# Two-layer Macaron trunk with a convolution block and latent attention

A Trainium2 kernel in Tile, and a series of changes to it. Each change is traced through the code, then its result is given.

The kernel keeps 256 rows of width 1024 in the two `h` tiles and passes them through half-step FFN, convolution block and half-step FFN, then half-step FFN, latent attention, half-step FFN and a final norm. Weights stream through `raw` on the sync queue and are split by ScalarE and VectorE into `hi` and `lo` F32R tiles, so each product with such a weight is three matmuls accumulated in PSUM. In `conv_in` the 31 taps of the eight channel blocks are divided among VectorE, GpSimd with ScalarE, and TensorE, the last through diagonal matrices that `diagonals()` builds beforehand in a pool of their own. PSUM banks come from tags `A`, `B` and `C` with 4, 3 and 1 slots, and SBUF tiles from pools whose tags fix the slots. Tile derives semaphore waits from the reads and writes of the tiles and from the release of their slots.

## The inputs

The reference program's inputs, by name, type and shape:

~~~text
x: float32 [1, 256, 1024]
positions: int32 [1, 256]
ffn_norm1: float32 [2, 1024]
ffn1_w1: float32 [2, 1024, 2816]
ffn1_w3: float32 [2, 1024, 2816]
ffn1_w2: float32 [2, 2816, 1024]
mix_norm: float32 [2, 1024]
ffn_norm2: float32 [2, 1024]
ffn2_w1: float32 [2, 1024, 2816]
ffn2_w3: float32 [2, 1024, 2816]
ffn2_w2: float32 [2, 2816, 1024]
conv_w_pw1: float32 [1, 1024, 2048]
conv_w_dw: float32 [1, 31, 1024]
conv_norm: float32 [1, 1024]
conv_w_pw2: float32 [1, 1024, 1024]
mla_w_a: float32 [1, 1024, 832]
mla_q_norm: float32 [1, 512]
mla_kv_norm: float32 [1, 256]
mla_w_uq: float32 [1, 512, 8, 192]
mla_w_ukv: float32 [1, 256, 8, 256]
mla_w_o: float32 [1, 1024, 1024]
final_norm: float32 [1024]
~~~

## The kernel

This version passes the check below.

~~~python
import math
from contextlib import ExitStack
import numpy as np
import concourse.bass as bass
import concourse.tile as tile
from concourse import mybir
from concourse.masks import make_identity
from concourse._compat import with_exitstack
F32 = mybir.dt.float32
F32R = mybir.dt.float32r
BF16 = mybir.dt.bfloat16
I32 = mybir.dt.int32
AF = mybir.ActivationFunctionType
ALU = mybir.AluOpType
AX = mybir.AxisListType
P = 128
D = 1024
S = 256
NT = S // P
KT = D // P
DFF = 2816
NF = DFF // P
HB = 2048
CHUNK = 64
TAPS = 31
PAD = TAPS - 1
H = 8
NOPE = 128
ROPE = 64
VH = 128
QL = 512
KVL = 256
THETA = 10000.0
EPS = 1e-6
RAW_BUFS = 3
W_BUFS = 4
WARM = 20
WARM_MS = 8
WARM_Z = 10
PIECES = 2
BEHIND = 6
CONV_CHUNKS = ((0, 1), (2, 3), (4, 5), (6, 7))
CONV_DVE = (((0, 0, 31), (2, 0, 31)), ((5, 0, 8), (7, 11, 31)))
CONV_POOL = ((1, 0, 31), (3, 0, 31), (5, 8, 31))
CONV_PE = ((4, 0, 31), (6, 0, 31), (7, 0, 11))
CONV_ORDER = (0, 2, 1, 4, 3, 6, 5, 7)
SCALE = float((NOPE + ROPE) ** -0.5)
GCOL = {}
_n = 0
for _name, _w in (("ffn1_0", 8), ("ffn1_1", 8), ("mix_0", 8), ("mix_1", 8), ("ffn2_0", 8),
                  ("ffn2_1", 8), ("conv", 8), ("q", 4), ("kv", 2)):
    GCOL[_name] = _n
    _n += _w
NG = _n
def _parts(x, n, bits):
    out = []
    for _ in range(n):
        e = math.frexp(x)[1] - bits
        p = math.floor(x * 2.0 ** -e) * 2.0 ** e
        out.append(p)
        x -= p
    return out + [x]
@with_exitstack
def trunk(ctx: ExitStack, tc: tile.TileContext, x, pos, invf, gains, gfin, wdw,
          f1w13, f1w2, f2w13, f2w2, cw1, cw2, wa, wuq, wukv, wo, out):
    nc = tc.nc
    const = ctx.enter_context(tc.tile_pool(name="const", bufs=1))
    rawp = ctx.enter_context(tc.tile_pool(name="raw", bufs=RAW_BUFS))
    wp = ctx.enter_context(tc.tile_pool(name="w", bufs=W_BUFS))
    xp = ctx.enter_context(tc.tile_pool(name="x", bufs=1))
    tmp = ctx.enter_context(tc.tile_pool(name="tmp", bufs=2))
    small = ctx.enter_context(tc.tile_pool(name="small", bufs=4))
    ps = ctx.enter_context(tc.tile_pool(name="ps", bufs=1, space=bass.MemoryType.PSUM))
    n_uid = [0]
    def uid(s):
        n_uid[0] += 1
        return f"{s}_{n_uid[0]}"
    BANKS = {"A": 4, "B": 3, "C": 1}
    def bank(tag, name):
        return ps.tile([P, 512], F32, tag=tag, name=uid(name), bufs=BANKS[tag])
    blocks = []
    for i in range(2):
        for w13, w2 in ((f1w13, f1w2), (f2w13, f2w2)):
            for cc_ in range(6):
                for m in range(2):
                    blocks += [w13[i, m, 2 * cc_ + a_] for a_ in range(2 if cc_ < 5 else 1)]
            blocks += [w2[i, a_] for a_ in range(NF // 2)]
            if w13 is f1w13:
                if i == 0:
                    blocks += [cw1[a_] for a_ in range(8)] + [cw2[a_] for a_ in range(KT // 2)]
                else:
                    blocks += [wa[0], wa[1], wa[2][:, :1280], wa[3][:, :1280]]
                    blocks += [wuq[2], wuq[0], wukv[0], wukv[1], wuq[1]]
                    blocks += [wo[a_] for a_ in range(H // 2)]
    loaded = []
    n_used = [0]
    ahead_of = {}
    def order(ins, first):
        tc.add_manual_dep(ins.ins, first.name, mybir.DependencyInfo(
            mybir.DependencyClass.NoSync, mybir.DependencyReason.DATA), reason="order")
    def behind(ins):
        for first in ahead_of.get(ins.ins.engine, [])[-BEHIND:]:
            order(ins, first)
    def load(src, pieces=1, dmas=1):
        n = src.shape[-1]
        raw = rawp.tile([P, HB], F32, tag="raw", name=uid("raw"))
        hi = wp.tile([P, HB], F32R, tag="hi", name=uid("hi"))
        lo = wp.tile([P, HB], F32R, tag="lo", name=uid("lo"))
        if dmas == 1:
            nc.sync.dma_start(raw[:, :n], src)
        for i in range(pieces):
            c = slice(i * n // pieces, (i + 1) * n // pieces)
            if dmas > 1:
                nc.sync.dma_start(raw[:, c], src[:, c])
            behind(nc.scalar.copy(hi[:, c], raw[:, c]))
            behind(nc.vector.tensor_sub(lo[:, c], raw[:, c], hi[:, c].bitcast(F32)))
        return hi, lo
    def urgent(f):
        def g(*args, **kw):
            traced = nc.cur_bb.bb.instructions
            n = len(traced)
            with tc.high_priority():
                r = f(*args, **kw)
            last = {ins.engine: ins for ins in traced[n:]}
            for engine, ins in last.items():
                ahead_of.setdefault(engine, []).append(ins)
            return r
        return g
    def load_ahead(ahead=W_BUFS - 2):
        while len(loaded) < min(len(blocks), n_used[0] + ahead):
            loaded.append(load(blocks[len(loaded)], *((4, 4) if len(loaded) < 2 else (PIECES, 1))))
    def weights(n=1, more=True):
        out = []
        for _ in range(n):
            n_used[0] += 1
            if more:
                load_ahead()
            else:
                load_ahead(0)
            out.append(loaded[n_used[0] - 1])
        return out
    G = const.tile([P, NG], F32, name="G")
    nc.sync.dma_start(G, gains)
    h = [const.tile([P, D], F32, name=f"h{tb}") for tb in range(NT)]
    ident = const.tile([P, P], F32, name="ident")
    make_identity(nc, ident)
    neghalf = const.tile([P, 1], F32, name="neghalf")
    nc.gpsimd.memset(neghalf, -0.5)
    nc.scalar.activation(const.tile([P, 1], F32, name="silu"), neghalf, AF.Silu)
    still = const.tile([P, 256], BF16, name="still")
    nc.vector.memset(still, 0.0)
    def keep_warm(n, tag="C", after=None):
        b = bank(tag, "warm")
        for _ in range(n):
            mm = nc.tensor.matmul(b[:, :256], still[:, :P], still, start=True, stop=True)
            if after is not None:
                order(mm, after.ins)
    keep_warm(WARM)
    def mm3(o, ah, al, bh, bl, start, stop):
        nc.tensor.matmul(o, ah, bl, start=start, stop=False)
        nc.tensor.matmul(o, ah, bh, start=False, stop=False)
        nc.tensor.matmul(o, al, bh, start=False, stop=stop)
    def tbs(tb):
        return slice(tb * P, (tb + 1) * P)
    def rstd(src, n, name, scale_in=1.0):
        nh = n // 2
        ss = small.tile([P, 2], F32, tag="ss", name=uid("ss"))
        for i in range(2):
            junk = tmp.tile([P, 512], F32, tag="s", name=uid("junk"))
            nc.scalar.activation(junk[:, :nh], src[:, i * nh:(i + 1) * nh], AF.Square, scale=scale_in,
                                 accum_out=ss[:, i:i + 1])
        ms = small.tile([P, 2], F32, tag="ms", name=uid("ms"))
        nc.gpsimd.tensor_tensor(ms[:, 0:1], ss[:, 0:1], ss[:, 1:2], op=ALU.add)
        nc.gpsimd.tensor_scalar(ms[:, 1:2], ms[:, 0:1], 1.0 / n, EPS, op0=ALU.mult, op1=ALU.add)
        r = small.tile([P, 1], F32, tag="r", name=uid(name))
        nc.gpsimd.tensor_tensor(r, ms[:, 1:2], neghalf, op=ALU.pow)
        return r
    def transposed(src, q, n):
        b = bank("B", "tp")
        for j in range(n):
            nc.tensor.transpose(b[:, j * P:(j + 1) * P], src[:, (q + j) * P:(q + j + 1) * P], ident)
        return b
    @urgent
    def split_rows(src, q, n, gcol, dh, dl, tb):
        b = transposed(src, q, n)
        for j in range(n):
            k = q + j
            g = G[:, gcol + k:gcol + k + 1]
            nc.scalar.activation(dh[:, k, tbs(tb)], b[:, j * P:(j + 1) * P], AF.Copy, scale=g)
        for j in range(n):
            k = q + j
            g = G[:, gcol + k:gcol + k + 1]
            nc.vector.scalar_tensor_tensor(dl[:, k, tbs(tb)], b[:, j * P:(j + 1) * P], g,
                                           dh[:, k, tbs(tb)].bitcast(F32), op0=ALU.mult, op1=ALU.subtract)
    class Norm:
        def __init__(self, gname, half=False):
            self.col = GCOL[gname]
            self.half = half
            self.whole = False
            self.xh = xp.tile([P, KT, S], F32R, tag="Xh", name=uid("Xh"))
            self.xl = xp.tile([P, KT, S], F32R, tag="Xl", name=uid("Xl"))
            self.r = [None] * NT
            self.rh = [None] * NT
        def part(self, tb, q):
            split_rows(h[tb], 4 * q, 4, self.col, self.xh, self.xl, tb)
        @urgent
        def rms(self, tb):
            self.r[tb] = rstd(h[tb], D, "R")
            if self.half:
                r = small.tile([P, 1], F32, tag="rh", name=uid("rh"))
                nc.gpsimd.tensor_scalar(r, self.r[tb], 0.5, None, op0=ALU.mult)
                self.rh[tb] = r
        def early(self, i):
            if i == 1:
                self.part(0, 0)
            elif i == 2:
                self.part(0, 1)
                self.rms(0)
            elif i == 3:
                self.part(1, 0)
        def late(self):
            if not self.whole:
                self.part(1, 1)
                self.rms(1)
    class Final:
        def __init__(self, act):
            self.act = act
            self.gf = act.tile([P, D], F32, tag="gf", name="gf")
            nc.sync.dma_start(self.gf, gfin.partition_broadcast(P))
        def rows(self, tb):
            r = rstd(h[tb], D, "R")
            y = []
            for d in range(2):
                c = slice(d * 512, d * 512 + 512)
                t = self.act.tile([P, 512], F32, tag="hg", name=uid("hg"), bufs=4)
                nc.vector.tensor_mul(t, h[tb][:, c], self.gf[:, c])
                y.append(t)
            for d in range(2):
                c = slice(d * 512, d * 512 + 512)
                if d == 0:
                    nc.vector.tensor_scalar(y[d], y[d], r, None, op0=ALU.mult)
                else:
                    nc.scalar.activation(y[d], y[d], AF.Copy, scale=r)
                (nc.sync, nc.scalar)[d].dma_start(out[tbs(tb), c], y[d])
        def early(self, i):
            if i >= 2:
                self.rows(i - 2)
    class Rows:
        def __init__(self, zh, zl, nk):
            self.zh, self.zl, self.nk = zh, zl, nk
            self.o = {(tb, d): bank("A", "o") for tb in range(NT) for d in range(2)}
        def mm(self, part, i, tb, d):
            hi, lo = part
            for j in range(2):
                f = 2 * i + j
                c = slice(j * D + d * 512, j * D + d * 512 + 512)
                mm3(self.o[tb, d], self.zh[:, f, tbs(tb)], self.zl[:, f, tbs(tb)], hi[:, c], lo[:, c],
                    f == 0, f == self.nk - 1)
        def block(self, i):
            part, = weights()
            for tb in range(NT):
                for d in range(2):
                    self.mm(part, i, tb, d)
        def finish(self, rh, make_next, act):
            nb = self.nk // 2
            parts = weights(2)
            @urgent
            def add(tb, d):
                c = slice(d * 512, d * 512 + 512)
                if rh is None:
                    nc.vector.tensor_add(h[tb][:, c], self.o[tb, d], h[tb][:, c])
                else:
                    nc.vector.scalar_tensor_tensor(h[tb][:, c], self.o[tb, d], rh[tb], h[tb][:, c],
                                                   op0=ALU.mult, op1=ALU.add)
            nxt = None
            for i, (tb, d) in enumerate((tb, d) for tb in range(NT) for d in range(2)):
                for a, part in enumerate(parts):
                    self.mm(part, nb - 2 + a, tb, d)
                c = slice(d * 512, d * 512 + 512)
                add(tb, d)
                if nxt is None:
                    nxt = make_next(act)
                nxt.early(i)
            return nxt
    def ffn(X, make_next):
        with tc.tile_pool(name=uid("ffn"), bufs=1) as act:
            return ffn_in(act, X, make_next)
    def ffn_in(act, X, make_next):
        Gh = act.tile([P, NF, S], F32R, tag="Gh", name=uid("Gh"))
        Gl = act.tile([P, NF, S], F32R, tag="Gl", name=uid("Gl"))
        pend = []
        def flush():
            for c, tb, w, g in pend:
                b = transposed(g, 0, w // P)
                f = slice(4 * c, 4 * c + w // P)
                bv = b[:, :w].rearrange("p (j t) -> p j t", t=P)
                nc.scalar.copy(Gh[:, f, tbs(tb)], bv)
                nc.vector.tensor_sub(Gl[:, f, tbs(tb)], bv, Gh[:, f, tbs(tb)].bitcast(F32))
            pend.clear()
        for c in range(6):
            w = 512 if c < 5 else 256
            kn = HB // w
            u = {}
            for m in range(2):
                parts = weights(KT // kn, X.whole or c > 0 or m > 0)
                for tb in range(NT):
                    u[m, tb] = bank("A", "u")
                order = [(k, tb) for k in range(KT) for tb in range(NT)]
                if not (X.whole and c == 0 and m == 0):
                    order.sort(key=lambda t: (t[0] // kn, t[1]))
                if not X.whole and c == 0 and m == 0:
                    order.sort(key=lambda t: t[1])
                for i, (k, tb) in enumerate(order):
                    hi, lo = parts[k // kn]
                    j = k % kn
                    mm3(u[m, tb][:, :w], X.xh[:, k, tbs(tb)], X.xl[:, k, tbs(tb)], hi[:, j * w:(j + 1) * w],
                        lo[:, j * w:(j + 1) * w], k == 0, k == KT - 1)
                    if c == 0 and m == 0 and i == KT - 1:
                        X.late()
                        load_ahead()
                    if m == 0 and i == kn - 1:
                        flush()
            for tb in range(NT):
                s = tmp.tile([P, 512], F32, tag="s", name=uid("s"))
                nc.scalar.activation(s[:, :w], u[0, tb][:, :w], AF.Silu, scale=X.r[tb])
                g = tmp.tile([P, 512], F32, tag="g", name=uid("g"))
                nc.vector.tensor_mul(g[:, :w], s[:, :w], u[1, tb][:, :w])
                pend.append((c, tb, w, g))
        o = Rows(Gh, Gl, NF)
        for i in range(NF // 2 - 2):
            o.block(i)
            if i == 0:
                flush()
        return o.finish(X.rh, make_next, act)
    def conv(X, make_next):
        with tc.tile_pool(name="conv", bufs=1) as act:
            return conv_in(act, X, make_next)
    def conv_in(act, X, make_next):
        ones = const.tile([P, P], F32, name="ones")
        nc.gpsimd.memset(ones, 1.0)
        V = act.tile([P, KT, PAD + S], F32, tag="V", name="V")
        nc.gpsimd.memset(V[:, :, :PAD], 0.0)
        Y = act.tile([P, KT, S], F32, tag="Y", name="Y")
        acc = [bank(t, "acc") for t in "CB"]
        for b in acc:
            nc.vector.memset(b, 0.0)
        pend = []
        @urgent
        def flush():
            ks, tb, v = pend.pop(0)
            n = len(ks)
            b = transposed(v, 0, n)
            nc.scalar.copy(V[:, ks[0]:ks[0] + n, PAD + tb * P:PAD + (tb + 1) * P],
                           b[:, :n * P].rearrange("p (j t) -> p j t", t=P))
        @urgent
        def glu(u, n, tb):
            sg = tmp.tile([P, 512], F32, tag="s", name=uid("sg"))
            nc.scalar.activation(sg[:, :n], u[:, n:2 * n], AF.Sigmoid, scale=X.r[tb])
            v = tmp.tile([P, 512], F32, tag="g", name=uid("v"))
            nc.vector.scalar_tensor_tensor(v[:, :n], u[:, :n], X.r[tb], sg[:, :n], op0=ALU.mult, op1=ALU.mult)
            return v
        for i, ks in enumerate(CONV_CHUNKS):
            n = len(ks) * P
            w = 2 * n
            kn = HB // w
            parts = weights(len(ks), i > 0)
            u = [bank("A", "u") for _ in range(NT)]
            for tb in range(NT):
                for k in range(KT):
                    hi, lo = parts[k // kn]
                    j = k % kn
                    mm3(u[tb][:, :w], X.xh[:, k, tbs(tb)], X.xl[:, k, tbs(tb)], hi[:, j * w:(j + 1) * w],
                        lo[:, j * w:(j + 1) * w], k == 0, k == KT - 1)
                    if k == 3 and pend:
                        flush()
                if i == 0 and tb == 0:
                    X.late()
                    load_ahead()
                pend.append((ks, tb, glu(u[tb], n, tb)))
        part = {}
        def taps_dve(group):
            for i, (k, j0, j1) in enumerate(group):
                c = slice(i * S, (i + 1) * S)
                out = Y[:, k, :]
                for j in range(j0, j1):
                    v, w = V[:, k, j:j + S], dw[:, k, j:j + 1]
                    y = acc[(j - j0) % 2][:, c]
                    if j - j0 < 2:
                        nc.vector.tensor_scalar(y, v, w, None, op0=ALU.mult)
                    else:
                        nc.vector.scalar_tensor_tensor(out if j == j1 - 1 else y, v, w, y,
                                                       op0=ALU.mult, op1=ALU.add)
                nc.vector.tensor_add(out, acc[(j1 - j0) % 2][:, c], out)
        def taps_pool(k, j0, j1):
            y = Y[:, k, :]
            if j1 - j0 < TAPS:
                y = act.tile([P, S], F32, name=uid("part"))
                part[k] = y
            for j in range(j0, j1):
                v, w = V[:, k, j:j + S], dw[:, k, j:j + 1]
                if j == j0:
                    nc.scalar.activation(y, v, AF.Copy, scale=w)
                else:
                    p = act.tile([P, S], F32, tag="prod", name=uid("prod"), bufs=6)
                    nc.scalar.activation(p, v, AF.Copy, scale=w)
                    nc.gpsimd.tensor_tensor(y, y, p, op=ALU.add)
        def taps_pe(k, j0, j1):
            b = bank("A", "y")
            for j in range(j0, j1):
                nc.tensor.matmul(b[:, :S], diag[k][:, j - j0, :], V[:, k, j:j + S], start=(j == j0),
                                 stop=(j == j1 - 1))
            return b[:, :S]
        def whole(k, j0, j1):
            y = taps_pe(k, j0, j1)
            if j1 - j0 < TAPS:
                nc.vector.tensor_add(Y[:, k, :], y, Y[:, k, :])
            else:
                nc.scalar.copy(Y[:, k, :], y)
        load_ahead(W_BUFS)
        while len(pend) > 1:
            flush()
        taps_dve(CONV_DVE[0])
        for item in CONV_POOL:
            taps_pool(*item)
        whole(*CONV_PE[0])
        flush()
        taps_dve(CONV_DVE[1])
        for k, p in part.items():
            nc.vector.tensor_add(Y[:, k, :], p, Y[:, k, :])
        msb = None
        for i, k in enumerate(CONV_ORDER):
            for item in CONV_PE[1:]:
                if item[0] == k:
                    whole(*item)
            if msb is None:
                msb = [bank(t, "ms") for t in "CB"]
            sq = act.tile([P, S], F32, tag="sq", name=uid("sq"), bufs=2)
            nc.scalar.activation(sq, Y[:, k, :], AF.Square)
            for tb in range(NT):
                last = nc.tensor.matmul(msb[tb][:, :1], sq[:, tbs(tb)], ones[:, :1], start=(i == 0),
                                        stop=(i == KT - 1))
        nc.scalar.activation(small.tile([P, 1], F32, tag="silu", name="silu2"), sq[:, :1], AF.Silu)
        keep_warm(WARM_MS, "A", last)
        ms = small.tile([P, NT], F32, tag="msc", name="msc")
        for tb in range(NT):
            nc.vector.tensor_scalar(ms[:, tb:tb + 1], msb[tb][:, :1], 1.0 / D, EPS, op0=ALU.mult, op1=ALU.add)
        rc = small.tile([P, NT], F32, tag="rc", name="rc")
        nc.gpsimd.tensor_tensor(rc, ms, neghalf.to_broadcast([P, NT]), op=ALU.pow)
        rb = bank("C", "rb")
        for tb in range(NT):
            dg = act.tile([P, P], F32, tag="dg", name=uid("dg"), bufs=2)
            nc.vector.tensor_scalar(dg, ident, rc[:, tb:tb + 1], None, op0=ALU.mult)
            last = nc.tensor.matmul(rb[:, tbs(tb)], ones, dg, start=True, stop=True)
        keep_warm(WARM_Z, "A", last)
        Z = act.tile([P, 2 * KT, S], F32R, tag="Z", name="Z")
        Zh, Zl = Z[:, :KT, :], Z[:, KT:, :]
        for k in range(KT):
            z = act.tile([P, S], F32, tag="prod", name=uid("z"), bufs=6)
            nc.vector.tensor_mul(z, Y[:, k, :], rb[:, :S])
            g = G[:, GCOL["conv"] + k:GCOL["conv"] + k + 1]
            nc.scalar.activation(Zh[:, k, :], z, AF.Silu, scale=g)
            z2 = act.tile([P, S], F32, tag="prod", name=uid("z2"), bufs=6)
            nc.scalar.activation(z2, z, AF.Silu, scale=g)
            nc.vector.tensor_sub(Zl[:, k, :], z2, Zh[:, k, :].bitcast(F32))
        o = Rows(Zh, Zl, KT)
        for i in range(KT // 2 - 2):
            o.block(i)
        return o.finish(None, make_next, act)
    def rope_tables():
        pi = const.tile([P, NT], I32, name="pi")
        nc.sync.dma_start(pi, pos)
        fr = const.tile([P, 32], F32, name="fr")
        nc.sync.dma_start(fr, invf)
        pf = const.tile([P, NT], F32, name="pf")
        nc.vector.tensor_copy(pf, pi)
        ang = const.tile([P, NT, 32], F32, name="ang")
        for tb in range(NT):
            nc.vector.tensor_scalar(ang[:, tb, :], fr, pf[:, tb:tb + 1], None, op0=ALU.mult)
        a = ang.rearrange("p t f -> p (t f)")
        shape = [P, NT * 32]
        magic = 1.5 * 2.0 ** 23
        k = const.tile(shape, F32, name="turns")
        nc.vector.tensor_scalar(k, a, 1.0 / (2 * math.pi), magic, op0=ALU.mult, op1=ALU.add)
        nc.vector.tensor_scalar(k, k, -magic, None, op0=ALU.add)
        kh = const.tile(shape, F32, name="turns_h")
        nc.vector.tensor_scalar(kh, k, 1.0 / 2048, magic, op0=ALU.mult, op1=ALU.add)
        nc.vector.tensor_scalar(kh, kh, -magic, 2048.0, op0=ALU.add, op1=ALU.mult)
        kl = const.tile(shape, F32, name="turns_l")
        nc.vector.tensor_sub(kl, k, kh)
        r = const.tile(shape, F32, name="red")
        nc.vector.tensor_copy(r, a)
        for p in _parts(2 * math.pi, 3, 12):
            for kk in (kh, kl):
                nc.vector.scalar_tensor_tensor(r, kk, -p, r, op0=ALU.mult, op1=ALU.add)
        lim = 3.1415925
        nc.vector.tensor_scalar(r, r, -lim, lim, op0=ALU.max, op1=ALU.min)
        ra = const.tile(shape, F32, name="red_abs")
        nc.vector.tensor_scalar(ra, r, -1.0, None, op0=ALU.mult)
        nc.vector.tensor_max(ra, ra, r)
        nc.vector.tensor_scalar(ra, ra, -1.0, math.pi / 2, op0=ALU.mult, op1=ALU.add)
        cc = const.tile([P, NT, 2, 32], F32, name="cc")
        sn = const.tile([P, NT, 2, 32], F32, name="sn")
        r3 = r.rearrange("p (t f) -> p t f", f=32)
        ra3 = ra.rearrange("p (t f) -> p t f", f=32)
        for i in range(2):
            nc.scalar.activation(cc[:, :, i, :], ra3, AF.Sin)
        nc.scalar.activation(sn[:, :, 0, :], r3, AF.Sin, scale=-1.0)
        nc.scalar.activation(sn[:, :, 1, :], r3, AF.Sin)
        return cc, sn
    def rope(dst, src, n, cc, sn, tb):
        w = n * 64
        t1 = tmp.tile([P, 512], F32, tag="s", name=uid("rp1"))
        t2 = tmp.tile([P, 512], F32, tag="g", name=uid("rp2"))
        a = t1[:, :w].rearrange("p (n i f) -> p n i f", i=2, f=32)
        b = t2[:, :w].rearrange("p (n i f) -> p n i f", i=2, f=32)
        full = [P, n, 2, 32]
        nc.vector.tensor_tensor(a, src, cc[:, tb, :, :].unsqueeze(1).to_broadcast(full), op=ALU.mult)
        for i in range(2):
            nc.vector.tensor_tensor(b[:, :, i, :], src[:, :, 1 - i, :],
                                    sn[:, tb, i, :].unsqueeze(1).to_broadcast([P, n, 32]), op=ALU.mult)
        nc.vector.tensor_add(dst, t1[:, :w], t2[:, :w])
    def mla(X, make_next, cc, sn):
        with tc.tile_pool(name="mla", bufs=1) as act:
            return mla_in(act, X, make_next, cc, sn)
    def mla_in(act, X, make_next, cc, sn):
        R = X.r
        CQ = act.tile([P, H, S], F32R, tag="CQ", name="CQ")
        CQh, CQl = CQ[:, :4, :], CQ[:, 4:, :]
        CKh = act.tile([P, 2, S], F32R, tag="CKh", name="CKh")
        CKl = act.tile([P, 2, S], F32R, tag="CKl", name="CKl")
        KR = act.tile([P, S], F32, tag="KR", name="KR")
        mq = const.tile([P, P], BF16, name="mq")
        nc.gpsimd.memset(mq, 0.0)
        nc.gpsimd.memset(mq[0:1, :CHUNK], 1.0)
        mk = const.tile([P, CHUNK], BF16, name="mk")
        nc.gpsimd.memset(mk, 0.0)
        nc.gpsimd.memset(mk[0:1, :], -1e30)
        def low(parts, w, tb):
            u = bank("A", "a")
            for a in range(2):
                hi, lo = parts[a]
                for j in range(4):
                    k = 4 * a + j
                    mm3(u[:, :w], X.xh[:, k, tbs(tb)], X.xl[:, k, tbs(tb)], hi[:, j * w:(j + 1) * w],
                        lo[:, j * w:(j + 1) * w], k == 0, k == KT - 1)
            return u
        @urgent
        def normed(u, n, tb):
            r2 = rstd(u[:, :n], n, "r2", scale_in=R[tb])
            rr = small.tile([P, 1], F32, tag="rr", name=uid("rr"))
            nc.gpsimd.tensor_tensor(rr, r2, R[tb], op=ALU.mult)
            cn = act.tile([P, n], F32, tag=f"cn{n}", name=uid("cn"), bufs=2)
            nc.vector.tensor_scalar(cn, u[:, :n], rr, None, op0=ALU.mult)
            return cn
        def key_rope(u, tb):
            kx = act.tile([P, 64], F32, tag="kx", name=uid("kx"), bufs=2)
            nc.vector.tensor_scalar(kx, u[:, KVL:KVL + ROPE], R[tb], None, op0=ALU.mult)
            kd = act.tile([P, 2, 64], F32, tag="kd", name=uid("kd"), bufs=2)
            for i in range(2):
                rope(kd[:, i, :], kx.rearrange("p (n i f) -> p n i f", n=1, i=2), 1, cc, sn, tb)
            return kd.rearrange("p i f -> p (i f)")
        parts = weights(2, False)
        cq, ck, kd = [], [], []
        for tb in range(NT):
            u = low(parts, QL, tb)
            if tb == 0:
                X.late()
                load_ahead()
            cq.append(normed(u, QL, tb))
        parts = weights(2)
        for tb in range(NT):
            u = low(parts, KVL + ROPE, tb)
            ck.append(normed(u, KVL, tb))
            kd.append(key_rope(u, tb))
            split_rows(cq[tb], 0, 4, GCOL["q"], CQh, CQl, tb)
        QR = act.tile([P, 4, S], F32, tag="QR", name="QR")
        KN = xp.tile([P, H, S], F32, tag="Xh", name="KN")
        QN = xp.tile([P, H, S], F32, tag="Xl", name="QN")
        VV = act.tile([P, NT, H * VH], F32, tag="VV", name="VV")
        def nope(part, dst, nk, ch, cl, width, h0, heads):
            hi, lo = part
            for i in range(heads[0], heads[1], 2):
                b = bank("A", "nope")
                for e in range(2):
                    for k in range(nk):
                        c = slice(k * width + (i + e) * P, k * width + (i + e + 1) * P)
                        mm3(b[:, e * S:(e + 1) * S], hi[:, c], lo[:, c], ch[:, k, :], cl[:, k, :],
                            k == 0, k == nk - 1)
                nc.scalar.copy(dst[:, h0 + i:h0 + i + 2, :], b.rearrange("p (e t) -> p e t", t=S))
        (hi, lo), = weights()
        qr = []
        for tb in range(NT):
            u = bank("A", "qr")
            for k in range(4):
                mm3(u, CQh[:, k, tbs(tb)], CQl[:, k, tbs(tb)], hi[:, k * 512:(k + 1) * 512],
                    lo[:, k * 512:(k + 1) * 512], k == 0, k == 3)
            if tb == 0:
                for t in range(NT):
                    split_rows(ck[t], 0, 2, GCOL["kv"], CKh, CKl, t)
            q = act.tile([P, 512], F32, tag="cn512", name=uid("qrope"), bufs=2)
            rope(q, u.rearrange("p (n i f) -> p n i f", i=2, f=32), H, cc, sn, tb)
            qr.append(q)
        part, = weights()
        nope(part, QN, 4, CQh, CQl, 512, 0, (0, 4))
        for t in range(NT):
            b = transposed(kd[t], 0, 1)
            nc.scalar.copy(KR[:, tbs(t)], b[:, :P])
        for tb in range(NT):
            b = transposed(qr[tb], 0, 4)
            nc.scalar.copy(QR[:, :, tbs(tb)], b.rearrange("p (j t) -> p j t", t=P))
        kpart, = weights()
        nope(kpart, KN, 2, CKh, CKl, D, 0, (0, H))
        (hi, lo), = weights()
        for tb in range(NT):
            for d in range(2):
                b = bank("A", "v")
                for k in range(2):
                    c = slice(k * D + d * 512, k * D + d * 512 + 512)
                    mm3(b, CKh[:, k, tbs(tb)], CKl[:, k, tbs(tb)], hi[:, c], lo[:, c], k == 0, k == 1)
                nc.scalar.copy(VV[:, tb, d * 512:(d + 1) * 512], b)
        Oh = act.tile([P, H, S], F32R, tag="Oh", name="Oh")
        Ol = act.tile([P, H, S], F32R, tag="CQ", name="Ol")
        def scores(hd):
            half = slice(64 * (hd % 2), 64 * (hd % 2) + 64)
            b = bank("B", "sc")
            sc = {0: b[:, :P], 1: b[:, P:P + S]}
            for qb in range(NT):
                n = (qb + 1) * P
                nc.tensor.matmul(sc[qb], QN[:, hd, tbs(qb)], KN[:, hd, :n], start=True, stop=False)
                nc.tensor.matmul(sc[qb], QR[half, hd // 2, tbs(qb)], KR[half, :n], start=False, stop=False)
                nc.tensor.matmul(sc[qb][:, n - CHUNK:n], mq, mk, start=False, stop=True)
            return softmax(sc)
        @urgent
        def softmax(sc):
            nm = small.tile([P, NT], F32, tag="nm", name=uid("nm"))
            sm = small.tile([P, NT], F32, tag="sm", name=uid("sm"))
            pr = act.tile([P, 3 * P], F32, tag="pr", name=uid("pr"), bufs=3)
            pn = {0: pr[:, :P], 1: pr[:, P:]}
            for qb in range(NT):
                nc.vector.reduce_max(nm[:, qb:qb + 1], sc[qb], axis=AX.X)
            nc.vector.tensor_scalar(nm, nm, -SCALE, None, op0=ALU.mult)
            for qb in range(NT):
                nc.scalar.activation(pn[qb], sc[qb], AF.Exp, scale=SCALE, bias=nm[:, qb:qb + 1],
                                     accum_out=sm[:, qb:qb + 1])
            nc.vector.reciprocal(sm, sm)
            for qb in range(NT):
                nc.vector.tensor_scalar(pn[qb], pn[qb], sm[:, qb:qb + 1], None, op0=ALU.mult)
            return pr
        def probs(pr):
            b = transposed(pr, 0, 3)
            pt = act.tile([P, 3 * P], F32, tag="ptT", name=uid("ptT"), bufs=2)
            nc.scalar.copy(pt, b[:, :3 * P])
            return pt
        def values(hd, pt):
            b = bank("C", "pv")
            nc.tensor.matmul(b[:, :S], VV[:, 0, hd * VH:(hd + 1) * VH], pt[:, :S], start=True, stop=False)
            nc.tensor.matmul(b[:, P:S], VV[:, 1, hd * VH:(hd + 1) * VH], pt[:, S:], start=False, stop=True)
            nc.scalar.copy(Oh[:, hd, :], b[:, :S])
            nc.vector.tensor_sub(Ol[:, hd, :], b[:, :S], Oh[:, hd, :].bitcast(F32))
        pr, pt = {}, {}
        pr[0] = scores(0)
        part, = weights()
        nope(part, QN, 4, CQh, CQl, 512, 4, (0, 2))
        pr[1] = scores(1)
        nope(part, QN, 4, CQh, CQl, 512, 4, (2, 4))
        o = Rows(Oh, Ol, H)
        for i in range(2, H + 3):
            if i < H:
                pr[i] = scores(i)
            if i - 2 < H:
                pt[i - 2] = probs(pr[i - 2])
            if i - 3 in pt:
                values(i - 3, pt[i - 3])
            if i in (6, 8):
                o.block((i - 6) // 2)
        return o.finish(None, make_next, act)
    dw = const.tile([P, KT, TAPS], F32, name="dw")
    diag = {}
    apart = ExitStack()
    dpool = apart.enter_context(tc.tile_pool(name="diag", bufs=1))
    def diagonals():
        nc.sync.dma_start(dw, wdw)
        for k, j0, j1 in CONV_PE:
            diag[k] = dpool.tile([P, j1 - j0, P], F32, name=f"diag{k}")
            for j in range(j0, j1, 4):
                n = min(4, j1 - j)
                nc.gpsimd.tensor_tensor(diag[k][:, j - j0:j - j0 + n, :],
                                        ident.unsqueeze(1).to_broadcast([P, n, P]),
                                        dw[:, k, j:j + n].unsqueeze(2).to_broadcast([P, n, P]), op=ALU.mult)
    X = Norm("ffn1_0", half=True)
    for q in range(2):
        for tb in range(NT):
            c = slice(q * 512, q * 512 + 512)
            nc.sync.dma_start(h[tb][:, c], x[tbs(tb), c])
            X.part(tb, q)
        ahead_of.clear()
        load_ahead(q + 1)
    for tb in range(NT):
        X.rms(tb)
    ahead_of.clear()
    X.whole = True
    diagonals()
    X = ffn(X, lambda act: Norm("mix_0"))
    X = conv(X, lambda act: Norm("ffn2_0", half=True))
    apart.close()
    X = ffn(X, lambda act: Norm("ffn1_1", half=True))
    X = ffn(X, lambda act: Norm("mix_1"))
    cc, sn = rope_tables()
    X = mla(X, lambda act: Norm("ffn2_1", half=True), cc, sn)
    ffn(X, Final)
def _layout(x, positions, ffn_norm1, ffn1_w1, ffn1_w3, ffn1_w2, mix_norm, ffn_norm2,
            ffn2_w1, ffn2_w3, ffn2_w2, conv_w_pw1, conv_w_dw, conv_norm, conv_w_pw2,
            mla_w_a, mla_q_norm, mla_kv_norm, mla_w_uq, mla_w_ukv, mla_w_o, final_norm):
    c = np.ascontiguousarray
    def cols(w, width):
        k, n = w.shape
        return c(w.reshape(k // P, P, n // width, width).transpose(2, 1, 0, 3)).reshape(n // width, P, -1)
    def up(w):
        a = cols(w[:, :2560], 512).reshape(5, P, 2, HB).transpose(0, 2, 1, 3).reshape(10, P, HB)
        b = cols(w[:, 2560:], 256)
        return np.concatenate([a, b])
    def rows(w):
        k, n = w.shape
        return c(w.reshape(k // (2 * P), 2, P, n).transpose(0, 2, 1, 3)).reshape(k // (2 * P), P, 2 * n)
    def halves(w):
        k, n = w.shape
        return c(w.reshape(2, k // (2 * P), P, n).transpose(0, 2, 1, 3)).reshape(2, P, -1)
    g = lambda v: v.reshape(-1, P).T
    gains = c(np.concatenate([g(ffn_norm1[0]), g(ffn_norm1[1]), g(mix_norm[0]), g(mix_norm[1]),
                              g(ffn_norm2[0]), g(ffn_norm2[1]), g(conv_norm[0]), g(mla_q_norm[0]),
                              g(mla_kv_norm[0])], axis=1))
    cw1 = []
    for ks in CONV_CHUNKS:
        n = len(ks)
        w = conv_w_pw1[0].reshape(KT, P, 2, KT, P)[:, :, :, ks[0]:ks[0] + n, :]
        cw1.append(w.reshape(n, KT // n, P, 2 * n * P).transpose(0, 2, 1, 3).reshape(n, P, HB))
    wa = mla_w_a[0]
    waq = halves(wa[:, :QL])
    wak = halves(wa[:, QL:])
    wak = np.concatenate([wak, np.zeros((2, P, HB - wak.shape[2]), wak.dtype)], axis=2)
    uq = mla_w_uq[0]
    uqn = cols(c(uq[:, :, :NOPE]).reshape(QL, H * NOPE), 512)
    uqr = cols(c(uq[:, :, NOPE:]).reshape(QL, H * ROPE), 512)
    ukv = mla_w_ukv[0]
    ukv2 = [cols(c(ukv[:, :, s]).reshape(KVL, D), D) for s in (slice(0, NOPE), slice(NOPE, None))]
    invf = (THETA ** (-2.0 * np.arange(ROPE // 2) / ROPE)).astype(np.float32)
    return {
        "x": c(x[0]),
        "pos": c(positions[0].reshape(NT, P).T),
        "invf": c(np.broadcast_to(invf, (P, ROPE // 2))),
        "gains": gains,
        "gfin": c(final_norm),
        "wdw": c(conv_w_dw[0].reshape(TAPS, KT, P).transpose(2, 1, 0)),
        "f1w13": np.stack([np.stack([up(ffn1_w1[i]), up(ffn1_w3[i])]) for i in range(2)]),
        "f1w2": np.stack([rows(ffn1_w2[i]) for i in range(2)]),
        "f2w13": np.stack([np.stack([up(ffn2_w1[i]), up(ffn2_w3[i])]) for i in range(2)]),
        "f2w2": np.stack([rows(ffn2_w2[i]) for i in range(2)]),
        "cw1": np.concatenate(cw1),
        "cw2": rows(conv_w_pw2[0]),
        "wa": np.concatenate([waq, wak]),
        "wuq": np.concatenate([uqn, uqr]),
        "wukv": np.concatenate(ukv2),
        "wo": rows(mla_w_o[0]),
    }
def build(shapes):
    import concourse.bacc as _bacc
    nc = _bacc.Bacc("TRN2", target_bir_lowering=False, num_devices=1)
    args = [nc.dram_tensor(f"in_{n}", s, mybir.dt.from_np(np.dtype(d)), kind="ExternalInput").ap()
            for n, s, d in shapes]
    out = nc.dram_tensor("out", (S, D), F32, kind="ExternalOutput").ap()
    with tile.TileContext(nc, schedule_with_timeline_sim=True) as tc:
        trunk(tc, *args, out)
    return nc
def kernel(**inputs):
    from concourse.bass_utils import run_bass_kernel_spmd as _run
    arrays = _layout(**{k: np.asarray(v) for k, v in inputs.items()})
    nc = build([(n, a.shape, a.dtype) for n, a in arrays.items()])
    r = _run(nc, [{f"in_{n}": a for n, a in arrays.items()}], core_ids=[0])
    return r.results[0]["out"].reshape(1, S, D)
~~~

## The check

Each version is built for the chip and then run in the instruction-level simulator with its race detector on. The run must end, and the outputs must be finite and agree with the reference within bounds. A version can fail by a data race (a PSUM bank conflict among them), a semaphore race, a deadlock, NaN or inf, wrong values, a read of memory that it has not written, or a refusal by the build. The simulator fills memory that was never written with NaN and refuses most reads of bytes that still belong to an earlier tile. Tile gives a tile its slot at its first write; tiles of one tag take their slots in the order in which the code first writes them, while other ready work may be reordered; a deadlock over slots is found when the kernel is built.

## Change 1, to the kernel above

~~~diff
--- before.py
+++ after.py
@@ -336,22 +336,34 @@
         with tc.tile_pool(name="conv", bufs=1) as act:
             return conv_in(act, X, make_next)
     def conv_in(act, X, make_next):
+        dw = const.tile([P, KT, TAPS], F32, name="dw")
+        nc.sync.dma_start(dw, wdw)
         ones = const.tile([P, P], F32, name="ones")
         nc.gpsimd.memset(ones, 1.0)
         V = act.tile([P, KT, PAD + S], F32, tag="V", name="V")
         nc.gpsimd.memset(V[:, :, :PAD], 0.0)
         Y = act.tile([P, KT, S], F32, tag="Y", name="Y")
-        acc = [bank(t, "acc") for t in "CB"]
-        for b in acc:
-            nc.vector.memset(b, 0.0)
+        diag = {}
+        nd = 0
+        for k, j0, j1 in CONV_PE:
+            n = j1 - j0
+            diag[k] = act.tile([P, 32 if n == TAPS else n, P], F32, tag=f"diag{nd}", name=uid("diag"))
+            nd += 1
+        def diagonals(i):
+            k, j0, j1 = CONV_PE[i]
+            for j in range(j0, j1, 4):
+                n = min(4, j1 - j)
+                behind(nc.gpsimd.tensor_tensor(diag[k][:, j - j0:j - j0 + n, :],
+                                               ident.unsqueeze(1).to_broadcast([P, n, P]),
+                                               dw[:, k, j:j + n].unsqueeze(2).to_broadcast([P, n, P]), op=ALU.mult))
         pend = []
-        @urgent
         def flush():
-            ks, tb, v = pend.pop(0)
-            n = len(ks)
-            b = transposed(v, 0, n)
-            nc.scalar.copy(V[:, ks[0]:ks[0] + n, PAD + tb * P:PAD + (tb + 1) * P],
-                           b[:, :n * P].rearrange("p (j t) -> p j t", t=P))
+            for ks, tb, v in pend:
+                n = len(ks)
+                b = transposed(v, 0, n)
+                nc.scalar.copy(V[:, ks[0]:ks[0] + n, PAD + tb * P:PAD + (tb + 1) * P],
+                               b[:, :n * P].rearrange("p (j t) -> p j t", t=P))
+            pend.clear()
         @urgent
         def glu(u, n, tb):
             sg = tmp.tile([P, 512], F32, tag="s", name=uid("sg"))
@@ -379,18 +391,19 @@
                 pend.append((ks, tb, glu(u[tb], n, tb)))
         part = {}
         def taps_dve(group):
+            banks = [bank(t, "acc") for t in "CB"]
             for i, (k, j0, j1) in enumerate(group):
                 c = slice(i * S, (i + 1) * S)
                 out = Y[:, k, :]
                 for j in range(j0, j1):
                     v, w = V[:, k, j:j + S], dw[:, k, j:j + 1]
-                    y = acc[(j - j0) % 2][:, c]
+                    acc = banks[(j - j0) % 2][:, c]
                     if j - j0 < 2:
-                        nc.vector.tensor_scalar(y, v, w, None, op0=ALU.mult)
+                        nc.vector.tensor_scalar(acc, v, w, None, op0=ALU.mult)
                     else:
-                        nc.vector.scalar_tensor_tensor(out if j == j1 - 1 else y, v, w, y,
+                        nc.vector.scalar_tensor_tensor(out if j == j1 - 1 else acc, v, w, acc,
                                                        op0=ALU.mult, op1=ALU.add)
-                nc.vector.tensor_add(out, acc[(j1 - j0) % 2][:, c], out)
+                nc.vector.tensor_add(out, banks[(j1 - j0) % 2][:, c], out)
         def taps_pool(k, j0, j1):
             y = Y[:, k, :]
             if j1 - j0 < TAPS:
@@ -403,7 +416,7 @@
                 else:
                     p = act.tile([P, S], F32, tag="prod", name=uid("prod"), bufs=6)
                     nc.scalar.activation(p, v, AF.Copy, scale=w)
-                    nc.gpsimd.tensor_tensor(y, y, p, op=ALU.add)
+                    nc.gpsimd.tensor_tensor(y[k], y[k], p, op=ALU.add)
         def taps_pe(k, j0, j1):
             b = bank("A", "y")
             for j in range(j0, j1):
~~~

The change loads `dw` and allocates `diag` inside `conv_in`, adds a local `diagonals(i)`, makes `flush` drain all of `pend`, takes accumulator banks per `taps_dve` call, and indexes the `taps_pool` accumulator as `y[k]`. Two things are to be checked: whether every local `diag[k]` tile is written before `taps_pe` reads it, and whether `y[k]` names the same `[P, S]` region as `p`.

The loop over `CONV_PE` makes inner tiles for channels 4, 6 and 7, and `taps_pe` reads `diag[k]` by that inner name. The call `diagonals()` stands in `trunk`, outside `conv_in`, so it runs the outer function and fills the outer `diag`. The inner tiles reach `taps_pe` unwritten. Their 37.5 KiB also bring the `conv` pool from 42.9 to 80.4 KiB, while the other pools already hold 163.6 of SBUF's 208 KiB. Both are faults, but neither is met first.

`taps_pool(*item)` is traced before `whole(*CONV_PE[0])` and before the `conv` pool closes. Its first item is `(1, 0, 31)`, where `y = Y[:, k, :]` is already the `[128, 256]` region of channel 1. At `j = 1` the index in `y[k]` acts on the leading axis, the partitions, and leaves one axis of 256. The Trainium skill's page "SBUF — State Buffer" states that an operand's partitions come from its dim 0 alone. The `tensor_tensor` therefore pairs 256 partitions with the 128 of `p`, and the build stops there.

Verdict: the build refuses it.

Result: the version was refused by the build.

~~~text
AssertionError: tensor_tensor partition size mismatch: AP[0] has 256 partitions, AP[2] has 128 partitions
  line 717, in trunk: X = conv(X, lambda act: Norm("ffn2_0", half=True))
  line 337, in conv: return conv_in(act, X, make_next)
  line 437, in conv_in: taps_pool(*item)
  line 419, in taps_pool: nc.gpsimd.tensor_tensor(y[k], y[k], p, op=ALU.add)
~~~

## Change 2, to the kernel above

~~~diff
--- before.py
+++ after.py
@@ -336,14 +336,13 @@
         with tc.tile_pool(name="conv", bufs=1) as act:
             return conv_in(act, X, make_next)
     def conv_in(act, X, make_next):
+        dw = const.tile([P, KT, TAPS], F32, name="dw")
+        nc.sync.dma_start(dw, wdw)
         ones = const.tile([P, P], F32, name="ones")
         nc.gpsimd.memset(ones, 1.0)
         V = act.tile([P, KT, PAD + S], F32, tag="V", name="V")
         nc.gpsimd.memset(V[:, :, :PAD], 0.0)
         Y = act.tile([P, KT, S], F32, tag="Y", name="Y")
-        acc = [bank(t, "acc") for t in "CB"]
-        for b in acc:
-            nc.vector.memset(b, 0.0)
         pend = []
         @urgent
         def flush():
@@ -379,23 +378,27 @@
                 pend.append((ks, tb, glu(u[tb], n, tb)))
         part = {}
         def taps_dve(group):
+            banks = [bank(t, "acc") for t in "CB"]
             for i, (k, j0, j1) in enumerate(group):
                 c = slice(i * S, (i + 1) * S)
                 out = Y[:, k, :]
+                if j1 - j0 < TAPS:
+                    out = act.tile([P, S], F32, name=uid("part"))
+                    part.setdefault(k, []).append(out)
                 for j in range(j0, j1):
                     v, w = V[:, k, j:j + S], dw[:, k, j:j + 1]
-                    y = acc[(j - j0) % 2][:, c]
+                    acc = banks[(j - j0) % 2][:, c]
                     if j - j0 < 2:
-                        nc.vector.tensor_scalar(y, v, w, None, op0=ALU.mult)
+                        nc.vector.tensor_scalar(acc, v, w, None, op0=ALU.mult)
                     else:
-                        nc.vector.scalar_tensor_tensor(out if j == j1 - 1 else y, v, w, y,
+                        nc.vector.scalar_tensor_tensor(out if j == j1 - 1 else acc, v, w, acc,
                                                        op0=ALU.mult, op1=ALU.add)
-                nc.vector.tensor_add(out, acc[(j1 - j0) % 2][:, c], out)
+                nc.vector.tensor_add(out, banks[(j1 - j0) % 2][:, c], out)
         def taps_pool(k, j0, j1):
             y = Y[:, k, :]
             if j1 - j0 < TAPS:
                 y = act.tile([P, S], F32, name=uid("part"))
-                part[k] = y
+                part.setdefault(k, []).append(y)
             for j in range(j0, j1):
                 v, w = V[:, k, j:j + S], dw[:, k, j:j + 1]
                 if j == j0:
@@ -410,10 +413,11 @@
                 nc.tensor.matmul(b[:, :S], diag[k][:, j - j0, :], V[:, k, j:j + S], start=(j == j0),
                                  stop=(j == j1 - 1))
             return b[:, :S]
-        def whole(k, j0, j1):
-            y = taps_pe(k, j0, j1)
-            if j1 - j0 < TAPS:
-                nc.vector.tensor_add(Y[:, k, :], y, Y[:, k, :])
+        def whole(k, y):
+            if k in part:
+                for p in part[k]:
+                    nc.vector.tensor_add(Y[:, k, :], y, p)
+                    y = Y[:, k, :]
             else:
                 nc.scalar.copy(Y[:, k, :], y)
         load_ahead(W_BUFS)
@@ -422,16 +426,17 @@
         taps_dve(CONV_DVE[0])
         for item in CONV_POOL:
             taps_pool(*item)
-        whole(*CONV_PE[0])
+        whole(CONV_PE[0][0], taps_pe(*CONV_PE[0]))
         flush()
         taps_dve(CONV_DVE[1])
-        for k, p in part.items():
-            nc.vector.tensor_add(Y[:, k, :], p, Y[:, k, :])
+        for k in sorted(set(part) - {k for k, _, _ in CONV_PE}):
+            nc.vector.tensor_add(Y[:, k, :], part[k][0], part[k][1])
+        last_y = {}
         msb = None
         for i, k in enumerate(CONV_ORDER):
             for item in CONV_PE[1:]:
                 if item[0] == k:
-                    whole(*item)
+                    whole(k, taps_pe(*item))
             if msb is None:
                 msb = [bank(t, "ms") for t in "CB"]
             sq = act.tile([P, S], F32, tag="sq", name=uid("sq"), bufs=2)
~~~

The change loads a second `dw` inside `conv_in`, takes accumulator banks per `taps_dve` call, and keeps partial tap sums in lists under `part`. Two things are to be checked: whether the inner `dw` takes its place in `const` only after every reader of the outer `dw` is done, and whether `Y[:, 5, :]` and `Y[:, 7, :]` each receive every tap range exactly once.

The pool `const` has one buffer per tag, so the inner `dw` takes the slot of the outer one. The outer tile is read by the 8 + 8 + 3 `tensor_tensor` calls of `diagonals()`, traced before `conv`, and none needs the inner tile. The inner `dma_start` waits for them, so this place holds.

For channel 5, taps 8 to 30 and 0 to 7 are `part[5][0]` and `part[5][1]`, joined by one add. For channel 7, `whole` adds taps 0 to 10 to the part with 11 to 30. Each range counts once.

Space decides. The Trainium skill's page "SBUF — State Buffer" gives 224 KiB less 16 of descriptor scratch. `raw` 24, `w` 64, `x` 16, `tmp` 8, `diag` 36.5 and, padded to 32 bytes, `small` 1.25 and `const` 13.8 leave at most 44.4 KiB. The `conv` pool holds `V` 8.94, `Y` 8, `prod` 6, `sq` 2, `dg` 1, `Z` 16 and now three separately named 1 KiB parts: 44.94 KiB. The pool has no room.

Verdict: the build refuses it.

Result: the version was refused by the build.

~~~text
ValueError: Not enough space for pool "conv" with 44.9375 kb per partition, max_allocated=0 in MemoryType.SB. There was 44.25 kb per partition left
  Pool allocated at kernel.py:336
  line 782, in kernel: nc = build([(n, a.shape, a.dtype) for n, a in arrays.items()])
  line 777, in build: trunk(tc, *args, out)
~~~

## Change 3, to the kernel above

~~~diff
--- before.py
+++ after.py
@@ -336,22 +336,34 @@
         with tc.tile_pool(name="conv", bufs=1) as act:
             return conv_in(act, X, make_next)
     def conv_in(act, X, make_next):
+        dw = const.tile([P, KT, TAPS], F32, name="dw")
+        nc.sync.dma_start(dw, wdw)
         ones = const.tile([P, P], F32, name="ones")
         nc.gpsimd.memset(ones, 1.0)
         V = act.tile([P, KT, PAD + S], F32, tag="V", name="V")
         nc.gpsimd.memset(V[:, :, :PAD], 0.0)
         Y = act.tile([P, KT, S], F32, tag="Y", name="Y")
-        acc = [bank(t, "acc") for t in "CB"]
-        for b in acc:
-            nc.vector.memset(b, 0.0)
+        diag = {}
+        nd = 0
+        for k, j0, j1 in CONV_PE:
+            n = j1 - j0
+            diag[k] = act.tile([P, 32 if n == TAPS else n, P], F32, tag=f"diag{nd}", name=uid("diag"))
+            nd += 1
+        def diagonals(i):
+            k, j0, j1 = CONV_PE[i]
+            for j in range(j0, j1, 4):
+                n = min(4, j1 - j)
+                behind(nc.gpsimd.tensor_tensor(diag[k][:, j - j0:j - j0 + n, :],
+                                               ident.unsqueeze(1).to_broadcast([P, n, P]),
+                                               dw[:, k, j:j + n].unsqueeze(2).to_broadcast([P, n, P]), op=ALU.mult))
         pend = []
-        @urgent
         def flush():
-            ks, tb, v = pend.pop(0)
-            n = len(ks)
-            b = transposed(v, 0, n)
-            nc.scalar.copy(V[:, ks[0]:ks[0] + n, PAD + tb * P:PAD + (tb + 1) * P],
-                           b[:, :n * P].rearrange("p (j t) -> p j t", t=P))
+            for ks, tb, v in pend:
+                n = len(ks)
+                b = transposed(v, 0, n)
+                nc.scalar.copy(V[:, ks[0]:ks[0] + n, PAD + tb * P:PAD + (tb + 1) * P],
+                               b[:, :n * P].rearrange("p (j t) -> p j t", t=P))
+            pend.clear()
         @urgent
         def glu(u, n, tb):
             sg = tmp.tile([P, 512], F32, tag="s", name=uid("sg"))
@@ -379,18 +391,19 @@
                 pend.append((ks, tb, glu(u[tb], n, tb)))
         part = {}
         def taps_dve(group):
+            banks = [bank(t, "acc") for t in "CB"]
             for i, (k, j0, j1) in enumerate(group):
                 c = slice(i * S, (i + 1) * S)
                 out = Y[:, k, :]
                 for j in range(j0, j1):
                     v, w = V[:, k, j:j + S], dw[:, k, j:j + 1]
-                    y = acc[(j - j0) % 2][:, c]
+                    acc = banks[(j - j0) % 2][:, c]
                     if j - j0 < 2:
-                        nc.vector.tensor_scalar(y, v, w, None, op0=ALU.mult)
+                        nc.vector.tensor_scalar(acc, v, w, None, op0=ALU.mult)
                     else:
-                        nc.vector.scalar_tensor_tensor(out if j == j1 - 1 else y, v, w, y,
+                        nc.vector.scalar_tensor_tensor(out if j == j1 - 1 else acc, v, w, acc,
                                                        op0=ALU.mult, op1=ALU.add)
-                nc.vector.tensor_add(out, acc[(j1 - j0) % 2][:, c], out)
+                nc.vector.tensor_add(out, banks[(j1 - j0) % 2][:, c], out)
         def taps_pool(k, j0, j1):
             y = Y[:, k, :]
             if j1 - j0 < TAPS:
~~~

The change loads `dw` and allocates `diag` inside `conv_in`, defines a local `diagonals(i)`, makes `flush` drain all of `pend`, and takes accumulator banks per `taps_dve` call. Two things are to be checked: whether each channel's `V` rows are filled by `flush` before the taps that read them, and whether every local `diag[k]` holds its diagonals before `taps_pe` reads it.

Each pass over a chunk and `tb` appends one entry to `pend`, and the next pass drains it at `k == 3`. After eight passes only `(6, 7)` with `tb` 1 remains, so `while len(pend) > 1` is skipped. The taps of channels 0, 2, 1, 3, 5 and 4 follow, and their rows are complete. The `flush()` before `taps_dve(CONV_DVE[1])` completes 6 and 7 before their taps. This place holds.

The inner `diag` tiles are read by `taps_pe`, while `diagonals()` in `trunk` fills the outer `diag`. The inner ones hold nothing, which is a fault too.

Space stops the build in any case. The inner tiles take 32, 32 and 11 matrices of 512 bytes, 37.5 KiB. With `V` 8.94, `Y` 8, one part 1, `prod` 6, `sq` 2, `dg` 1 and `Z` 16, `conv` needs 80.4 KiB. Of 208 usable KiB, `raw` 24, `w` 64, `x` 16, `tmp` 8, the outer `diag` 36.5, and padded `small` 1.25 and `const` 13.8 leave at most 44.4. The pool cannot be placed.

Verdict: the build refuses it.

Result: the version was refused by the build.

~~~text
ValueError: Not enough space for pool "conv" with 80.4375 kb per partition, max_allocated=0 in MemoryType.SB. There was 44.25 kb per partition left
  Pool allocated at kernel.py:336
  line 790, in kernel: nc = build([(n, a.shape, a.dtype) for n, a in arrays.items()])
  line 785, in build: trunk(tc, *args, out)
~~~

## Change 4, to the kernel above

~~~diff
--- before.py
+++ after.py
@@ -341,9 +341,6 @@
         V = act.tile([P, KT, PAD + S], F32, tag="V", name="V")
         nc.gpsimd.memset(V[:, :, :PAD], 0.0)
         Y = act.tile([P, KT, S], F32, tag="Y", name="Y")
-        acc = [bank(t, "acc") for t in "CB"]
-        for b in acc:
-            nc.vector.memset(b, 0.0)
         pend = []
         @urgent
         def flush():
@@ -379,23 +376,27 @@
                 pend.append((ks, tb, glu(u[tb], n, tb)))
         part = {}
         def taps_dve(group):
+            banks = [bank(t, "acc") for t in "CB"]
             for i, (k, j0, j1) in enumerate(group):
                 c = slice(i * S, (i + 1) * S)
                 out = Y[:, k, :]
+                if j1 - j0 < TAPS:
+                    out = act.tile([P, S], F32, tag=f"part{k}", name=uid("part"))
+                    part.setdefault(k, []).append(out)
                 for j in range(j0, j1):
                     v, w = V[:, k, j:j + S], dw[:, k, j:j + 1]
-                    y = acc[(j - j0) % 2][:, c]
+                    acc = banks[(j - j0) % 2][:, c]
                     if j - j0 < 2:
-                        nc.vector.tensor_scalar(y, v, w, None, op0=ALU.mult)
+                        nc.vector.tensor_scalar(acc, v, w, None, op0=ALU.mult)
                     else:
-                        nc.vector.scalar_tensor_tensor(out if j == j1 - 1 else y, v, w, y,
+                        nc.vector.scalar_tensor_tensor(out if j == j1 - 1 else acc, v, w, acc,
                                                        op0=ALU.mult, op1=ALU.add)
-                nc.vector.tensor_add(out, acc[(j1 - j0) % 2][:, c], out)
+                nc.vector.tensor_add(out, banks[(j1 - j0) % 2][:, c], out)
         def taps_pool(k, j0, j1):
             y = Y[:, k, :]
             if j1 - j0 < TAPS:
-                y = act.tile([P, S], F32, name=uid("part"))
-                part[k] = y
+                y = act.tile([P, S], F32, tag=f"part{k}", name=uid("part"))
+                part.setdefault(k, []).append(y)
             for j in range(j0, j1):
                 v, w = V[:, k, j:j + S], dw[:, k, j:j + 1]
                 if j == j0:
@@ -410,10 +411,11 @@
                 nc.tensor.matmul(b[:, :S], diag[k][:, j - j0, :], V[:, k, j:j + S], start=(j == j0),
                                  stop=(j == j1 - 1))
             return b[:, :S]
-        def whole(k, j0, j1):
-            y = taps_pe(k, j0, j1)
-            if j1 - j0 < TAPS:
-                nc.vector.tensor_add(Y[:, k, :], y, Y[:, k, :])
+        def whole(k, y):
+            if k in part:
+                for p in part[k]:
+                    nc.vector.tensor_add(Y[:, k, :], y, p)
+                    y = Y[:, k, :]
             else:
                 nc.scalar.copy(Y[:, k, :], y)
         load_ahead(W_BUFS)
@@ -422,19 +424,20 @@
         taps_dve(CONV_DVE[0])
         for item in CONV_POOL:
             taps_pool(*item)
-        whole(*CONV_PE[0])
+        whole(CONV_PE[0][0], taps_pe(*CONV_PE[0]))
         flush()
         taps_dve(CONV_DVE[1])
-        for k, p in part.items():
-            nc.vector.tensor_add(Y[:, k, :], p, Y[:, k, :])
+        for k in sorted(set(part) - {k for k, _, _ in CONV_PE}):
+            nc.vector.tensor_add(Y[:, k, :], part[k][0], part[k][1])
+        last_y = {}
         msb = None
         for i, k in enumerate(CONV_ORDER):
             for item in CONV_PE[1:]:
                 if item[0] == k:
-                    whole(*item)
+                    whole(k, taps_pe(*item))
             if msb is None:
                 msb = [bank(t, "ms") for t in "CB"]
-            sq = act.tile([P, S], F32, tag="sq", name=uid("sq"), bufs=2)
+            sq = act.tile([P, S], F32, tag="sq", name=uid("sq"), bufs=3)
             nc.scalar.activation(sq, Y[:, k, :], AF.Square)
             for tb in range(NT):
                 last = nc.tensor.matmul(msb[tb][:, :1], sq[:, tbs(tb)], ones[:, :1], start=(i == 0),
@@ -676,12 +679,10 @@
         return o.finish(None, make_next, act)
     dw = const.tile([P, KT, TAPS], F32, name="dw")
     diag = {}
-    apart = ExitStack()
-    dpool = apart.enter_context(tc.tile_pool(name="diag", bufs=1))
     def diagonals():
         nc.sync.dma_start(dw, wdw)
         for k, j0, j1 in CONV_PE:
-            diag[k] = dpool.tile([P, j1 - j0, P], F32, name=f"diag{k}")
+            diag[k] = const.tile([P, j1 - j0, P], F32, name=f"diag{k}")
             for j in range(j0, j1, 4):
                 n = min(4, j1 - j)
                 nc.gpsimd.tensor_tensor(diag[k][:, j - j0:j - j0 + n, :],
@@ -702,7 +703,6 @@
     diagonals()
     X = ffn(X, lambda act: Norm("mix_0"))
     X = conv(X, lambda act: Norm("ffn2_0", half=True))
-    apart.close()
     X = ffn(X, lambda act: Norm("ffn1_1", half=True))
     X = ffn(X, lambda act: Norm("mix_1"))
     cc, sn = rope_tables()
~~~

The change keeps partial tap sums in tiles tagged by channel, takes accumulator banks per `taps_dve` call, gives `sq` three buffers, and moves the `diag` tiles into `const`. Two things are to be checked: whether SBUF holds those `diag` tiles beside every later pool, including that of `Final`, and whether tag `part5` has a slot for each of its simultaneously live tiles.

`diag[k] = const.tile(...)` keeps 31 + 31 + 11 matrices of 512 bytes, 36.5 KiB, to the end of `trunk`. With the rest of `const` 13.8 and `small` 1.25, padded to 32 bytes, `raw` 24, `w` 64, `x` 16 and `tmp` 8, 163.6 of the 208 usable KiB are held and at most 44.4 remain. The first pool to exceed that is `conv`: `V` 8.94, `Y` 8, `prod` 6, `sq` now 3, `dg` 1, `Z` 16, `part5` 1 and `part7` 1 make 44.94 KiB. The pool with `Final` comes later and is over as well: `Gh` and `Gl` 44, `gf` 4, `hg` 8.

Tag `part5` has one slot and two tiles. `taps_pool(5, 8, 31)` writes the first. The tile of `(5, 0, 8)` then needs the slot, which is freed after the add of `part[k][0]` and `part[k][1]`. That add needs the second tile, so the circle is closed.

Slots are scheduled on leaving `TileContext`, after `trunk` must have placed its pools, so the missing space in `conv` is met first.

Verdict: the build refuses it.

Result: the version was refused by the build.

~~~text
ValueError: Not enough space for pool "conv" with 44.9375 kb per partition, max_allocated=0 in MemoryType.SB. There was 44.25 kb per partition left
  Pool allocated at kernel.py:336
  line 777, in kernel: nc = build([(n, a.shape, a.dtype) for n, a in arrays.items()])
  line 772, in build: trunk(tc, *args, out)
~~~

## Change 5, to the kernel above

~~~diff
--- before.py
+++ after.py
@@ -341,9 +341,6 @@
         V = act.tile([P, KT, PAD + S], F32, tag="V", name="V")
         nc.gpsimd.memset(V[:, :, :PAD], 0.0)
         Y = act.tile([P, KT, S], F32, tag="Y", name="Y")
-        acc = [bank(t, "acc") for t in "CB"]
-        for b in acc:
-            nc.vector.memset(b, 0.0)
         pend = []
         @urgent
         def flush():
@@ -379,18 +376,19 @@
                 pend.append((ks, tb, glu(u[tb], n, tb)))
         part = {}
         def taps_dve(group):
+            banks = [bank(t, "acc") for t in "CB"]
             for i, (k, j0, j1) in enumerate(group):
                 c = slice(i * S, (i + 1) * S)
                 out = Y[:, k, :]
                 for j in range(j0, j1):
                     v, w = V[:, k, j:j + S], dw[:, k, j:j + 1]
-                    y = acc[(j - j0) % 2][:, c]
+                    acc = banks[(j - j0) % 2][:, c]
                     if j - j0 < 2:
-                        nc.vector.tensor_scalar(y, v, w, None, op0=ALU.mult)
+                        nc.vector.tensor_scalar(acc, v, w, None, op0=ALU.mult)
                     else:
-                        nc.vector.scalar_tensor_tensor(out if j == j1 - 1 else y, v, w, y,
+                        nc.vector.scalar_tensor_tensor(out if j == j1 - 1 else acc, v, w, acc,
                                                        op0=ALU.mult, op1=ALU.add)
-                nc.vector.tensor_add(out, acc[(j1 - j0) % 2][:, c], out)
+                nc.vector.tensor_add(out, banks[(j1 - j0) % 2][:, c], out)
         def taps_pool(k, j0, j1):
             y = Y[:, k, :]
             if j1 - j0 < TAPS:
~~~

The change drops the two zeroed `acc` banks made at the start of `conv_in` and takes fresh `C` and `B` banks in each `taps_dve` call. Two things are to be checked: whether every column of `banks` is written before a tap step reads it, and whether the `C` and `B` slots can pass between `taps_dve`, `flush` and `msb` without a circular wait.

Each group has two items, and item `i` uses columns `i * S` to `(i + 1) * S` of both banks. The steps `j - j0` of 0 and 1 write `banks[0][:, c]` and `banks[1][:, c]` by `tensor_scalar`. Every later step reads the bank written two steps before. The closing `tensor_add` reads `banks[(j1 - j0) % 2]`, last written at step `j1 - j0 - 2`. The ranges are 31, 31, 8 and 20 taps long, so no column is read unwritten, and the zero fill had no reader.

Tag `C` has one slot, first written in `conv_in` by the first `taps_dve` call, the second, `msb[0]` and `rb`. Tag `B` has three slots and, after the earlier transposes, serves a bank of each call, the `flush()` between them and `msb[1]`. The first call needs `V` of channels 0 and 2, flushed before it, and its own adds read its banks last. The `flush()` tile ends at its `scalar.copy`. The second call ends the same way, and `msb` ends at the `tensor_scalar` into `ms`, before `rb`. Every release depends only on earlier code, so no circle forms.

Verdict: it passes the check.

Result: the version passed the check.

## Change 6, on top of change 5

~~~diff
--- before.py
+++ after.py
@@ -336,6 +336,8 @@
         with tc.tile_pool(name="conv", bufs=1) as act:
             return conv_in(act, X, make_next)
     def conv_in(act, X, make_next):
+        dw = const.tile([P, KT, TAPS], F32, name="dw")
+        nc.sync.dma_start(dw, wdw)
         ones = const.tile([P, P], F32, name="ones")
         nc.gpsimd.memset(ones, 1.0)
         V = act.tile([P, KT, PAD + S], F32, tag="V", name="V")
~~~

The change allocates another `dw` tile from `const` at the top of `conv_in` and loads `wdw` into it there. Two things are to be checked: whether the new `dw` can take a slot in `const` once the outer `dw` has served `diagonals`, and whether every tap weight read in `taps_dve` and `taps_pool` comes from the inner `dw` after its DMA has landed.

`const` has `bufs=1`, and both tiles are called `dw` with shape `[P, KT, TAPS]`, so they share one slot of 992 bytes and the pool does not grow. The outer tile is written by the `dma_start` in `diagonals()` and read there by 8 + 8 + 3 `tensor_tensor` calls for channels 4, 6 and 7. These need only that load and `ident`, and they are traced before `conv`. The inner tile claims the slot at its first write, the new `dma_start`, which waits for those 19 readers. None of them waits for anything in `conv_in`, so the slot passes over without a circle.

Assigning `dw` in `conv_in` makes the name local there, and `taps_dve` and `taps_pool`, nested in it, both take `dw[:, k, j:j + 1]` from the inner tile. The load is traced ahead of every tap, so Tile makes each reader wait for the DMA's completion. `taps_pe` reads `diag[k]`, whose tiles were filled from the outer `dw` and lie in another pool. Both loads bring the same `wdw`, so all taps use the same weights.

Verdict: it passes the check.

Result: the version passed the check.
